# A change to a kernel

A Trainium2 kernel in Tile for eight cores. Each change is traced through the code before it is run; then its result is given, and at the end why.

## The inputs

From the reference program:

~~~python
D_MODEL = 1024
BATCH = 1
SEQ = 1024
DEPTH = 1
N_ATT_HEADS = 8
ATT_HEAD_DIM = 128
ATT_WIDTH = N_ATT_HEADS * ATT_HEAD_DIM
KV_RANK = 256
IDX_HEADS = 8
IDX_DIM = 64
TOPK_MAX = 256
Q_BLOCK = 128
SSM_EXPAND = 2
D_INNER = SSM_EXPAND * D_MODEL
SSM_HEAD_DIM = 64
N_SSM_HEADS = D_INNER // SSM_HEAD_DIM
N_SSM_GROUPS = 4
HEADS_PER_GROUP = N_SSM_HEADS // N_SSM_GROUPS
D_STATE = 128
CONV_WIDTH = 4
CONV_DIM = D_INNER + 2 * N_SSM_GROUPS * D_STATE
CHUNK = 128
D_FF = 4 * D_MODEL
N_MOD = 6
EPS = 1e-6
IN_SPLITS = (ATT_WIDTH, KV_RANK, IDX_HEADS * IDX_DIM, IDX_DIM, IDX_HEADS,
             D_INNER, CONV_DIM, N_SSM_HEADS, D_MODEL, D_MODEL)
D_IN_PROJ = ATT_WIDTH + KV_RANK + IDX_HEADS * IDX_DIM + IDX_DIM + IDX_HEADS + D_INNER + CONV_DIM + N_SSM_HEADS + 2 * D_MODEL
kernel_name = "hybrid_dsa_ssd_adaln_block"
_drawn_inputs = setup_float32
def setup_float32(seed: int = 0) -> dict:
    key = jax.random.key(0)
    ks = jax.random.split(key, 24)
    L = DEPTH
    def nrm(k, shape, scale):
        return jax.random.normal(k, shape, jnp.float32) * scale
    dt_init = jnp.exp(jax.random.uniform(ks[12], (L, N_SSM_HEADS), jnp.float32,
                                         minval=math.log(1e-3), maxval=math.log(1e-1)))
    dt_bias = dt_init + jnp.log(-jnp.expm1(-dt_init))
    a_log = jnp.log(jax.random.uniform(ks[13], (L, N_SSM_HEADS), jnp.float32, minval=1.0, maxval=16.0))
    return {
        "x": nrm(ks[0], (BATCH, SEQ, D_MODEL), 1.0),
        "c": nrm(ks[1], (BATCH, D_MODEL), 1.0),
        "ada_w": nrm(ks[2], (L, D_MODEL, N_MOD * D_MODEL), D_MODEL ** -0.5),
        "ada_b": nrm(ks[3], (L, N_MOD * D_MODEL), 0.02),
        "norm_g": 1.0 + nrm(ks[4], (L, 4, D_MODEL), 0.05),
        "w_in": nrm(ks[5], (L, D_MODEL, D_IN_PROJ), D_MODEL ** -0.5),
        "kv_norm_g": 1.0 + nrm(ks[6], (L, KV_RANK), 0.05),
        "kidx_norm_g": 1.0 + nrm(ks[7], (L, IDX_DIM), 0.05),
        "w_uk": nrm(ks[8], (L, KV_RANK, N_ATT_HEADS, ATT_HEAD_DIM), KV_RANK ** -0.5),
        "w_uv": nrm(ks[9], (L, KV_RANK, N_ATT_HEADS, ATT_HEAD_DIM), KV_RANK ** -0.5),
        "conv_w": nrm(ks[10], (L, CONV_WIDTH, CONV_DIM), CONV_WIDTH ** -0.5),
        "conv_b": nrm(ks[11], (L, CONV_DIM), 0.02),
        "dt_bias": dt_bias,
        "a_log": a_log,
        "d_skip": 1.0 + nrm(ks[14], (L, N_SSM_HEADS), 0.1),
        "ssm_norm_g": 1.0 + nrm(ks[15], (L, D_INNER), 0.05),
        "w_o_att": nrm(ks[16], (L, ATT_WIDTH, D_MODEL), ATT_WIDTH ** -0.5),
        "w_o_ssd": nrm(ks[17], (L, D_INNER, D_MODEL), D_INNER ** -0.5),
        "w_out": nrm(ks[18], (L, D_MODEL, D_MODEL), D_MODEL ** -0.5),
        "w_up": nrm(ks[19], (L, D_MODEL, D_FF), D_MODEL ** -0.5),
        "w_down": nrm(ks[20], (L, D_FF, D_MODEL), D_FF ** -0.5),
    }
def setup_float32(seed=0):
    import zlib
    import numpy as np
    out = dict(_drawn_inputs(seed))
    spreads = {}
    factors = {'kv_norm_g': 4.764,
     'kidx_norm_g': 6.945,
     'conv_b': 23.885,
     'd_skip': 24.314,
     'ssm_norm_g': 7.73}
    for name, (base, spread) in spreads.items():
        noise = np.random.default_rng([zlib.crc32(name.encode()), seed]).standard_normal(out[name].shape)
        drawn = base * np.exp(spread * noise) if base else spread * noise
        out[name] = __import__('jax').numpy.asarray(drawn.astype(out[name].dtype))
    for name, factor in factors.items():
        out[name] = (out[name] * factor).astype(out[name].dtype)
    return out
def setup_inputs():
    return {k: jnp.asarray(v).astype(jnp.bfloat16) for k, v in setup_float32(0).items()}
~~~

## The kernel

This version passes the check below. Parts that the changes do not touch are left out, as marked.

~~~python
from concourse import mybir
import concourse.bass as bass
BF = mybir.dt.bfloat16
F32 = mybir.dt.float32
F16 = mybir.dt.float16
AX = mybir.AxisListType
ALU = mybir.AluOpType
ACT = mybir.ActivationFunctionType
EIGHT = ("core_a", "core_b", "hbm")
RG = [list(range(8))]
EPS = 1e-6
NEG = -30000.0
BIG = 59904.0
NA, NB = 7, 14
HD = mybir.dt.bfloat16
C_KV, C_QI, C_Z, C_XS, C_B, C_C, C_DT, C_GA, C_GS = 1024, 1280, 1864, 3912, 5960, 6472, 6984, 7016, 8040
def input_shard_spec():
    return {
        "x": (None, EIGHT, None),
        "c": (None, EIGHT),
        "ada_w": (None, EIGHT, None),
        "w_uk": (None, None, EIGHT, None),
        "w_uv": (None, None, EIGHT, None),
        "dt_bias": (None, EIGHT),
        "a_log": (None, EIGHT),
        "d_skip": (None, EIGHT),
    }
def kernel(tc, ins, outs):
    nc = tc.nc
    V, S, P, T, SP = nc.vector, nc.scalar, nc.gpsimd, nc.tensor, nc.sync
    pid = nc.partition_id()
    grp = pid // 2
    def dep(inst, on, why="order"):
        tc.add_manual_dep(
            inst.ins, on.ins.name,
            mybir.DependencyInfo(mybir.DependencyClass.Sync, mybir.DependencyReason.DATA),
            reason=why,
        )
    def coll(out, in_, stream=None, **kw):
        with tc.collective(replica_groups=RG, shared_outs=[out], sems=1, stream=stream) as cc:
            (r,) = cc.sems
            inc = cc.remote_dma_broadcast_einops(out, in_, remote_sem=r, **kw)
            cc.wait_inc(r, inc, acquire=[out])
    AG = dict(repeat="R p f -> S p R f")
    A2A = dict(rearrange="R p S f -> S p R f")
    from contextlib import ExitStack
    es = ExitStack()
    with es:
# ... lines 49 to 52 left out
        def big(n=1024, dt=F32):
            return pp.tile([128, n], dt, tag="big", bufs=2, name="big")
        def small(n=512, dt=F32):
            return pp.tile([128, n], dt, tag="small", bufs=4, name="small")
        def C(shape, dt, name):
            return cpool.tile(shape, dt, name=name)
        TAGS = {"rowb": "hT", "aE": "yv", "aT": "unsel", "mg": "kve", "mT": "msk", "xn": "qT", "h2T": "kT",
# ... lines 60 to 62 left out
        BUFS = {"raw": 2, "prT": 2, "k1": 4, "y1": 2}
        def A(shape, dt, name, bufs=1):
            tag = TAGS.get(name, name)
            return apool.tile(shape, dt, name=name, tag=tag, bufs=BUFS.get(tag, bufs))
        def ring(name):
            return wpool.tile([128, 8224], BF, tag="w", name=name)
# ... lines 69 to 73 left out
        xt = C([128, 1024], BF, "xt")
# ... lines 75 to 96 left out
        early = ring("early")
        hold = [None]
        identf = C([128, 128], F32, "identf")
        P.memset(identf[:], 0.0)
        P.affine_select(out=identf[:], in_=identf[:], compare_op=ALU.not_equal, fill=1.0, base=0,
                        pattern=[[-1, 128]], channel_multiplier=1)
        ident = C([128, 128], BF, "ident")
        V.tensor_copy(ident[:], identf[:])
        eps = C([128, 1], F32, "eps")
# ... lines 106 to 109 left out
        P.affine_select(out=tri[:], in_=ones[:], compare_op=ALU.is_ge, fill=0.0, base=0,
                        pattern=[[1, 128]], channel_multiplier=-1)
        strict = C([128, 128], F16, "strict")
        P.affine_select(out=strict[:], in_=ones[:], compare_op=ALU.is_gt, fill=0.0, base=0,
                        pattern=[[-1, 128]], channel_multiplier=1)
        wide = A([128, 1920], BF, "wide")
        V.memset(wide[:], BIG)
        P.affine_select(out=wide[:], in_=wide[:], compare_op=ALU.is_ge, fill=-BIG, base=896,
                        pattern=[[-1, 1920]], channel_multiplier=1)
# ... lines 119 to 132 left out
        def ada_part(wt, nt, first, **kw):
            ps = small()
            for i in range(nt):
                w, o = wt[i // 16], (i % 16) * 128
                T.matmul(ps[:, 2 * i:2 * i + 2], w[:, o:o + 128], chl[:], start=True, stop=True)
            mine = C([128, nt], F32, "amine%d" % first)
            red = V.tensor_reduce(mine[:], ps[:, 0:2 * nt].rearrange("p (t two) -> p t two", two=2), axis=AX.X, op=ALU.add)
            every = C([128, 8, nt], F32, "aevery%d" % first)
            coll(every[:], mine[:], **AG, **kw)
            return every, red
        def ada_sum(every, nt, first):
            res = C([128, nt], F32, "mod%d" % first)
            V.tensor_reduce(res[:], every[:].rearrange("p r f -> p f r"), axis=AX.X, op=ALU.add)
            V.tensor_tensor(res[:], res[:], cols[:, first:first + nt], op=ALU.add)
            return res
# ... lines 148 to 159 left out
        cols = C([128, 96], F32, "cols")
        V.tensor_copy(cols[:], pc[:, 0:96])
        def newton(ss, n, name):
            t = C([128, n], F32, name)
            xx = C([128, n], F32, name + "x")
            ti = C([128, n], mybir.dt.int32, name + "i")
            V.tensor_scalar(xx[:], ss, EPS, None, op0=ALU.add)
            V.tensor_scalar(ti[:], xx[:].bitcast(mybir.dt.int32), 1, None, op0=ALU.arith_shift_right)
            V.tensor_scalar(t[:].bitcast(mybir.dt.int32), ti[:], -1.0, float(0x5F3759DF), op0=ALU.mult, op1=ALU.add)
            u = C([128, n], F32, name + "u")
            for _ in range(3):
                V.tensor_tensor(u[:], t[:], t[:], op=ALU.mult)
                V.tensor_tensor(u[:], u[:], xx[:], op=ALU.mult)
                V.tensor_scalar(u[:], u[:], -0.5, 1.5, op0=ALU.mult, op1=ALU.add)
                V.tensor_tensor(t[:], t[:], u[:], op=ALU.mult)
            return t
        def rsq(ss, n, name):
            t = C([128, n], F32, name)
            S.activation(t[:], ss, ACT.Sqrt, bias=eps[:])
            V.reciprocal(t[:], t[:])
            return t
        def jk():
            return A([128, 1024], BF, "junk")
        junk = jk()
# ... lines 184 to 230 left out
        V.tensor_reduce(qsc[:, 0:1], pqi[:], axis=AX.X, op=ALU.max, apply_absolute_value=True)
        V.tensor_reduce(qsc[:, 1:2], pki[:, 64:72], axis=AX.X, op=ALU.max, apply_absolute_value=True)
        V.tensor_scalar(qsc[:, 0:2], qsc[:, 0:2], 1e-20, None, op0=ALU.max)
        V.reciprocal(qsc[:, 2:4], qsc[:, 0:2])
        V.tensor_scalar(qsc[:, 2:3], qsc[:, 2:3], 1.0 / 64, None, op0=ALU.mult)
        qit = A([128, 512], BF, "qit")
        S.activation(qit[:], pqi[:], ACT.Identity, scale=qsc[:, 2:3])
        wix = C([128, 8], F32, "wix")
        V.tensor_scalar(wix[:], pki[:, 64:72], qsc[:, 3:4], None, op0=ALU.mult)
        pt = small(512, BF)
        for j in range(4):
            T.transpose(pt[:, j * 128:(j + 1) * 128], qit[:, j * 128:(j + 1) * 128], ident[:])
        qiT = C([128, 4, 128], BF, "qiT")
        V.tensor_copy(qiT[:].rearrange("p j t -> p (j t)"), pt[:])
        dw = A([128, 8, 128], F16, "dw")
        for h in range(8):
            V.tensor_scalar(dw[:, h], ident[:], wix[:, h:h + 1], None, op0=ALU.mult)
        cwc = C([128, 4, 5], F32, "cwc")
        pcw = small(32, BF)
        for i in range(4):
            T.transpose(pcw[:, i * 8:i * 8 + 5], cw[:, i * 128:(i + 1) * 128], ident[0:5, 0:5])
        V.tensor_copy(cwc[:], pcw[:, 0:32].rearrange("p (i e) -> p i e", e=8)[:, :, 0:5])
        dI = C([128, 4, 128], BF, "dI")
        sz = early[:, 4096:6144].rearrange("p (c f) -> p c f", c=8)
        dtr = C([128, 8, 4], F32, "dtr")
        marks = {}
        def g_z():
            for c in range(8):
                ps = small()
                for k in range(8):
                    T.matmul(ps[:, 0:260], hT[:, c, k, :], w2z[:, k, :], start=k == 0, stop=k == 7)
                marks[c] = S.activation(sz[:, c], ps[:, 0:256], ACT.Silu)
                S.activation(dtr[:, c], ps[:, 256:260], ACT.Identity)
                yield
        xbcT = early[:, 0:4096].rearrange("p (i t) -> p i t", i=4)
        cdiag = [A([128, 2, 4, 128], BF, "cdiag") for _ in range(2)]
        for i in (2, 3, 0, 1):
            for tp in range(4):
                V.tensor_scalar(cdiag[i // 2][:, i % 2, tp], ident[:], cwc[:, i, tp:tp + 1], None, op0=ALU.mult)
        for h in range(4):
            P.tensor_scalar(dI[:, h], identf[:], hp[:, 2, h:h + 1], None, op0=ALU.mult)
        def g_xbc():
            later = None
# ... lines 274 to 278 left out
                def conv(j, i=i, raw=raw):
                    ps = small()
                    for tp in range(4):
                        T.matmul(ps[:], cdiag[i // 2][:, i % 2, tp], raw[:, 1 + tp + j * 512:1 + tp + (j + 1) * 512], start=tp == 0, stop=tp == 3)
                    S.activation(xbcT[:, i, j * 512:(j + 1) * 512], ps[:], ACT.Silu, bias=cwc[:, i, 4:5])
# ... lines 284 to 296 left out
        for _ in range(4):
            next(gz)
        hist = [marks[0], marks[1]]
        def paced(out, in_, on=None):
            d = SP.dma_start(out, in_)
            dep(d, hist[-2])
            if on is not None:
                dep(d, on)
            hist.append(d)
            return d
        paced(w2[:, :, 0:128], w_in[:, :, bass.ds(grp * 128 + C_B, 128)])
        paced(w2[:, :, 128:256], w_in[:, :, bass.ds(grp * 128 + C_C, 128)])
# ... lines 309 to 313 left out
        wuv = C([128, 2, 128], BF, "wuv")
        paced(wuv[:], ins["w_uv"][0].rearrange("(k p) h d -> p k (h d)", p=128))
        paced(w2[:, :, 772:900], w_in[:, :, bass.ds(pid * 128 + C_GA, 128)])
        paced(w2[:, :, 900:1028], w_in[:, :, bass.ds(pid * 128 + C_GS, 128)])
        segr = ring("segr")
        segs = segr[:, 0:4096].bitcast(F16).rearrange("p (c h l) -> p c h l", c=8, h=4)
        ada1 = [early[:, 6144:8192], segr[:, 4096:6144]]
        for i in range(2):
            paced(ada1[i], ins["ada_w"][0][:, 2048 + 2048 * i:4096 + 2048 * i])
        def wchunk(src, on=None):
            t = ring("w")[:, 0:8192].rearrange("p (k n) -> p k n", k=8)
            for q in range(4):
                paced(t[:, 2 * q:2 * q + 2], src[:, 2 * q:2 * q + 2], on if q == 0 else None)
            return t
        wos = ins["w_o_ssd"][0].rearrange("(j k p) n -> j p k n", p=128, k=8)
        w_os = [wchunk(wos[j]) for j in range(2)]
        w_oa = wchunk(ins["w_o_att"][0].rearrange("(k p) n -> p k n", p=128))
        wup = ins["w_up"][0].rearrange("(k p) (j n) -> j p k n", p=128, n=1024)
        wdn = ins["w_down"][0].rearrange("(j k p) n -> j p k n", p=128, k=8)
        acc = big()
        pend = []
        def accum():
            h, j, r = pend.pop(0)
            T.matmul(acc[:, j * 512:(j + 1) * 512], dw[:, h], r[:], start=h == 0, stop=h == 7)
# ... lines 338 to 354 left out
        for _ in gz:
# ... lines 356 to 372 left out
        def bisect(mid, i):
            V.tensor_scalar(msk[:], yv[:], mid, 0.0, op0=ALU.is_gt, op1=ALU.add, accum_out=bs[:, 2:3])
            V.tensor_scalar(bs[:, 2:3], bs[:, 2:3], 255.5, 0.5, op0=ALU.is_ge, op1=ALU.subtract)
            V.scalar_tensor_tensor(mid, bs[:, 2:3], w17[:, i:i + 1], mid, op0=ALU.mult, op1=ALU.add)
        gx = g_xbc()
        dA = C([128, 8, 4], F32, "dA")
        dA16 = C([128, 8, 4], F16, "dA16")
        ecs = C([128, 3, 8, 4], F32, "ecs")
        for i in range(4):
            bisect(bs[:, 0:1], i)
        V.tensor_tensor(dtr[:], dtr[:], hp[:, 0, :].unsqueeze(1).broadcast_to([128, 8, 4]), op=ALU.add)
        V.tensor_scalar(na[:], dtr2, -1.0, None, op0=ALU.mult)
        V.tensor_tensor(na[:], na[:], dtr2, op=ALU.min)
        S.activation(na[:], na[:], ACT.Exp)
        expa = C([128, 4], F32, "expa")
        S.activation(expa[:], hp[:, 1, :], ACT.Exp)
        next(gx)
        S.activation(na[:], na[:], ACT.Ln, bias=1.0)
        for i in range(4, NA):
            bisect(bs[:, 0:1], i)
            if i == 5:
                V.scalar_tensor_tensor(dts[:].rearrange("p c h -> p (c h)"), dtr2, 0.0, na[:], op0=ALU.max, op1=ALU.add)
                V.tensor_scalar(lnd[:], dts[:], 1e-37, None, op0=ALU.max)
                S.activation(lnd[:], lnd[:], ACT.Ln)
                V.scalar_tensor_tensor(dA[:], dts[:], -1.0, expa[:].unsqueeze(1).broadcast_to([128, 8, 4]), op0=ALU.mult, op1=ALU.mult)
                V.tensor_scalar(dA16[:], dA[:], -60000.0, None, op0=ALU.max)
        for c in range(8):
            P.tensor_tensor(segs[:, c], tri[:].unsqueeze(1).broadcast_to([128, 4, 128]),
                            dA16[:, c].unsqueeze(2).broadcast_to([128, 4, 128]), op=ALU.mult)
        for _ in gx:
            pass
        V.tensor_tensor(mx[:, 3:4], mx[:, 1:2], bs[:, 0:1], op=ALU.add)
        V.scalar_tensor_tensor(yv[:], acc[:], mx[:, 3:4], cm[:], op0=ALU.subtract, op1=ALU.min)
        for i in range(NA, NB):
            bisect(bs[:, 1:2], i)
        lohi = C([128, 3], F32, "lohi")
        V.scalar_tensor_tensor(lohi[:, 0:1], w17[:, NB - 1:NB], -1.5, bs[:, 1:2], op0=ALU.mult, op1=ALU.add)
        V.scalar_tensor_tensor(lohi[:, 1:2], w17[:, NB - 1:NB], 1.5, bs[:, 1:2], op0=ALU.mult, op1=ALU.add)
        V.tensor_scalar(msk[:], yv[:], lohi[:, 1:2], 0.0, op0=ALU.is_gt, op1=ALU.add, accum_out=lohi[:, 2:3])
        ge = A([128, 1024], BF, "ge")
        V.tensor_scalar(ge[:], yv[:], lohi[:, 0:1], None, op0=ALU.is_gt)
        V.tensor_scalar(lohi[:, 2:3], lohi[:, 2:3], -1.0, 256.5, op0=ALU.mult, op1=ALU.add)
        tie = A([128, 2, 1024], F16, "tie")
        pre, band = tie[:, 0], tie[:, 1]
        V.tensor_tensor_scan(pre, ge[:], msk[:], 0.0, op0=ALU.add, op1=ALU.subtract)
        V.tensor_tensor(band, ge[:], msk[:], op=ALU.subtract)
        V.tensor_scalar(pre, pre, lohi[:, 2:3], None, op0=ALU.is_lt)
        V.tensor_tensor(band, band, pre, op=ALU.mult)
        unsel = A([128, 1024], BF, "unsel")
        une = V.tensor_tensor(unsel[:], msk[:], band, op=ALU.is_equal)
        maskE = ring("maskE")[:, 0:8192].rearrange("p (r t) -> p r t", r=8)
        coll(maskE, unsel[:], stream="b", **AG)
        qT = A([128, 1024], BF, "qT")
        kT = A([128, 1024], BF, "kT")
        vv = A([128, 8, 128], BF, "vv")
        gm = [None]
        def g_fill():
            for j in range(2):
                ps = small()
                for k in range(8):
                    T.matmul(ps[:], w2q[:, k, :], hT[:, 4 * j:4 * j + 4, k, :], start=k == 0, stop=k == 7)
                    if k == 3:
                        yield
                S.activation(qT[:, j * 512:(j + 1) * 512], ps[:], ACT.Identity, scale=128.0 ** -0.5)
                yield
            for j in range(2):
                ps = small()
                for r in range(2):
                    T.matmul(ps[:], wuk[:, r], kve[:, 4 * j:4 * j + 4, r, :], start=r == 0, stop=r == 1)
                S.activation(kT[:, j * 512:(j + 1) * 512], ps[:], ACT.Identity)
                yield
            for j in range(2):
                ps = small()
                for b in range(4):
                    for r in range(2):
                        T.matmul(ps[:, b * 128:(b + 1) * 128], kve[:, 4 * j + b, r, :], wuv[:, r], start=r == 0, stop=r == 1)
                S.activation(vv[:, 4 * j:4 * j + 4].rearrange("p b d -> p (b d)"), ps[:], ACT.Identity)
                yield
            marks["ev1"], _ = ada_part(ada1, 32, 16, stream="b")
            gm[0] = segr[:, 6144:8192].rearrange("p (c f) -> p c f", c=8)
            for c in range(8):
                ps = small()
                for k in range(8):
                    T.matmul(ps[:, 0:256], hT[:, c, k, :], w2g[:, k, :], start=k == 0, stop=k == 7)
                S.activation(gm[0][:, c], ps[:, 0:256], ACT.Tanh, scale=0.5)
                yield
        state = A([128, 4, 64], F32, "state")
        pcs = small()
        for m, lh in enumerate((tri, strict, ones)):
            T.matmul(pcs[:, m * 32:(m + 1) * 32], lh[:], dA16[:].rearrange("p c h -> p (c h)"), start=True, stop=True)
        S.activation(ecs[:].rearrange("p m c h -> p (m c h)"), pcs[:, 0:96], ACT.Exp)
        w_end = C([128, 8, 4], F32, "w_end")
        stbs = {}
        cv = {}
        def bc(t):
            return t.unsqueeze(2).broadcast_to([128, 4, 64])
        def ssd_a(c):
            cs = slice(c * 128, (c + 1) * 128)
            pxt = small(512, BF)
            for i in (2, 0, 1):
                T.transpose(pxt[:, i * 128:(i + 1) * 128], xbcT[:, i, cs], ident[:])
            xtok = A([128, 384], BF, "xtok", bufs=2)
            S.activation(xtok[:], pxt[:, 0:384], ACT.Identity)
            xv = xtok[:, 0:256].rearrange("p (h e) -> p h e", e=64)
            xd = A([128, 4, 64], BF, "xd", bufs=2)
            P.tensor_tensor(xd[:], xv, bc(w_end[:, c]), op=ALU.mult)
            pseg = small()
            T.matmul(pseg[:], strict[:], segs[:, c].rearrange("p h l -> p (h l)"), start=True, stop=True)
            dec = A([128, 4, 128], BF, "dec")
            for h in range(4):
                S.activation(dec[:, h], pseg[:, h * 128:(h + 1) * 128], ACT.Exp, bias=lnd[:, c, h:h + 1])
            pcb = small()
            T.matmul(pcb[:, 0:128], xbcT[:, 2, cs], xbcT[:, 3, cs], start=True, stop=True)
            cbm = A([128, 128], BF, "cbm", bufs=2)
            V.tensor_tensor(cbm[:], pcb[:, 0:128], tri[:], op=ALU.mult)
            V.tensor_tensor(dec[:], dec[:], cbm[:].unsqueeze(1).broadcast_to([128, 4, 128]), op=ALU.mult)
            cv[c] = (xtok, xv, xd, dec)
        def ssd_s(c):
            xtok, xv, xd, dec = cv[c]
            pst = small()
            T.matmul(pst[:, 0:256], xtok[:, 256:384], xd[:].rearrange("p h e -> p (h e)"), start=True, stop=True)
            pv = pst[:, 0:256].rearrange("p (h e) -> p h e", e=64)
            if c == 0:
                V.tensor_copy(state[:], pv)
            else:
                V.tensor_tensor(state[:], state[:], pv, op=ALU.add)
            stbs[c + 1] = A([128, 256], BF, "stb", bufs=2)
            S.activation(stbs[c + 1][:], state[:].rearrange("p h e -> p (h e)"), ACT.Identity)
            if c < 6:
                P.tensor_tensor(state[:], state[:], bc(ecs[:, 2, c + 1]), op=ALU.mult)
        def ssd_b(c):
            cs = slice(c * 128, (c + 1) * 128)
            xtok, xv, xd, dec = cv[c]
            py = small()
            if c > 0:
                T.matmul(py[:, 256:512], xbcT[:, 3, cs], stbs[c][:], start=True, stop=True)
            for h in range(4):
                T.matmul(py[:, h * 64:(h + 1) * 64], dec[:, h], xv[:, h], start=True, stop=False)
                T.matmul(py[:, h * 64:(h + 1) * 64], dI[:, h], xv[:, h], start=False, stop=True)
            if c > 0:
                y1 = A([128, 4, 64], F32, "y1", bufs=2)
                V.tensor_tensor(y1[:], py[:, 256:512].rearrange("p (h e) -> p h e", e=64), bc(ecs[:, 0, c]), op=ALU.mult)
                y1f = y1[:].rearrange("p h e -> p (h e)")
                V.tensor_tensor(y1f, y1f, py[:, 0:256], op=ALU.add)
                P.tensor_tensor(sz[:, c], y1f, sz[:, c], op=ALU.mult)
            else:
                V.tensor_tensor(sz[:, c], py[:, 0:256], sz[:, c], op=ALU.mult)
        V.tensor_tensor(w_end[:], ecs[:, 1], dts[:], op=ALU.mult)
        am = A([128, 8, 128], BF, "am")
        sm = C([128, 8, 3], F32, "sm")
        prs = {}
        lastexp = [None]
        def att_a(b):
            n = 128 * (b + 1)
            ps = big()
            for o in range(0, n, 512):
                e = min(n, o + 512)
                T.matmul(ps[:, o:e], qT[:, b * 128:(b + 1) * 128], kT[:, o:e], start=True, stop=False)
                T.matmul(ps[:, o:e], negI[:], maskE[:, b, o:e], start=False, stop=True)
            V.tensor_reduce(sm[:, b, 0:1], ps[:, 0:n], axis=AX.X, op=ALU.max, negate=True)
            pr = A([128, 1028], BF, "pr")
            lastexp[0] = S.activation(pr[:, 0:n], ps[:, 0:n], ACT.Exp, bias=sm[:, b, 0:1], accum_out=sm[:, b, 1:2])
            prs[b] = pr
        prTs = {}
        def att_t(b):
            n = 128 * (b + 1)
            ptp = small(1024, BF)
            for i in range(b + 1):
                T.transpose(ptp[:, i * 128:(i + 1) * 128], prs[b][:, i * 128:(i + 1) * 128], ident[:])
            prTs[b] = A([128, 1024], BF, "prT")
            if b % 2:
                S.activation(prTs[b][:, 0:n], ptp[:, 0:n], ACT.Identity)
            else:
                V.tensor_copy(prTs[b][:, 0:n], ptp[:, 0:n])
        def att_v(b):
            po = small()
            for i in range(b + 1):
                T.matmul(po[:, 0:128], prTs[b][:, i * 128:(i + 1) * 128], vv[:, i], start=i == 0, stop=i == b)
            V.reciprocal(sm[:, b, 2:3], sm[:, b, 1:2])
            S.activation(am[:, b], po[:, 0:128], ACT.Identity, scale=sm[:, b, 2:3])
        fill = g_fill()
        def f(n):
            for _ in range(n):
                next(fill, None)
        f(4)
        ssd_a(0)
        f(2)
        for c in range(8):
            if c < 7:
                ssd_a(c + 1)
                f(1)
                ssd_s(c)
            f(1)
            ssd_b(c)
        f(100)
        yE = A([128, 8, 256], BF, "yE")
        coll(yE[:], sz, **A2A)
        gE = A([128, 8, 256], BF, "gE")
        coll(gE[:], gm[0], **A2A)
        def rowbc(v):
            ps = big()
            for k in range(8):
                T.matmul(ps[:, k * 128:(k + 1) * 128], rowv[:, v, k:k + 1].broadcast_to([128, 128]), identf[:], start=True, stop=True)
            S.activation(rowb[:, v], ps[:], ACT.Identity)
        junk = jk()
        ssg = C([128, 4], F32, "ssg")
        yT = early[:, 0:2048].rearrange("p (k t) -> p k t", k=16)
        pbh = []
        def g_wos():
            yEf = yE[:].rearrange("p r f -> p (r f)")
            for g in range(4):
                S.activation(junk[:, 0:512], yE[:, 2 * g:2 * g + 2].rearrange("p r f -> p (r f)"), ACT.Square, scale=512.0 ** -0.5, accum_out=ssg[:, g:g + 1])
            yield
            rig = newton(ssg[:], 4, "rig")
            for g in range(4):
                V.tensor_scalar(yE[:, 2 * g:2 * g + 2], yE[:, 2 * g:2 * g + 2], rig[:, g:g + 1], None, op0=ALU.mult)
            yield
            for q in range(4):
                ps = small(512, BF)
                for k in range(4):
                    T.transpose(ps[:, k * 128:(k + 1) * 128], yEf[:, (4 * q + k) * 128:(4 * q + k + 1) * 128], ident[:])
                V.tensor_tensor(yT[:, 4 * q:4 * q + 4], ps[:].rearrange("p (k t) -> p k t", t=128),
                                cols[:, 80 + 4 * q:84 + 4 * q].unsqueeze(2).broadcast_to([128, 4, 128]), op=ALU.mult)
                if q % 2:
                    yield
            pb = [small(), small()]
            pbh.extend(pb)
            for k in range(16):
                for j in range(2):
                    T.matmul(pb[j][:], yT[:, k], w_os[k // 8][:, k % 8, j * 512:(j + 1) * 512], start=k == 0, stop=k == 15)
                if k % 4 == 3:
                    yield
        wos_steps = g_wos()
        def w(n):
            for _ in range(n):
                next(wos_steps, None)
        mod1 = ada_sum(marks["ev1"], 32, 16)
        G2 = C([128, 8], F32, "G2")
        V.scalar_tensor_tensor(G2[:], mod1[:, 16:24], 1.0, cols[:, 64:72], op0=ALU.add, op1=ALU.mult)
        rowv = C([128, 2, 8], F32, "rowv")
        V.tensor_tensor(rowv[:, 0], mod1[:, 0:8], cols[:, 56:64], op=ALU.mult)
        V.tensor_tensor(rowv[:, 1], mod1[:, 24:32], cols[:, 72:80], op=ALU.mult)
        att_a(7)
        for b in range(6, -3, -1):
            if b >= 0:
                att_a(b)
            if b + 2 <= 7:
                att_v(b + 2)
            if b + 1 >= 0:
                att_t(b + 1)
            if b in (4, 3):
                w(1)
            if b in (1, 0):
                w(2)
        aE = A([128, 8, 128], BF, "aE")
        coll(aE[:], am[:], stream="b", **A2A)
        rowb = A([128, 2, 1024], F32, "rowb")
        rowbc(0)
        rowbc(1)
        w(10)
        dsq = C([128, 1], F32, "dsq")
        dep(S.activation(dsq[:], eps[:], ACT.Sqrt), lastexp[0])
        V.tensor_scalar(gE[:], gE[:], 0.5, 0.5, op0=ALU.mult, op1=ALU.add)
        w_ot = wchunk(ins["w_out"][0].rearrange("(k p) n -> p k n", p=128))
        wu = [None] * 4
        wd = [None] * 4
        order = [("u", 0), ("u", 1), ("d", 0), ("u", 2), ("d", 1), ("u", 3), ("d", 2), ("d", 3)]
        for kind, j in order:
            if kind == "u":
                wu[j] = wchunk(wup[j])
            else:
                wd[j] = wchunk(wdn[j])
        brs = A([128, 8, 128], F32, "brs")
        for j in range(2):
            V.tensor_tensor(brs[:, 4 * j:4 * j + 4], pbh[j][:].rearrange("p (r t) -> p r t", t=128), gE[:, 4 * j:4 * j + 4, 128:256], op=ALU.mult)
        def transpose8(src, name, evac):
            dst = A([128, 8, 128], BF, name)
            for q in range(2):
                ps = small(512, BF)
                for k in range(4):
                    T.transpose(ps[:, k * 128:(k + 1) * 128], src[:, (4 * q + k) * 128:(4 * q + k + 1) * 128], ident[:])
                evac(dst, ps, q)
            return dst
        def plain(dst, ps, q):
            o = dst[:, 4 * q:4 * q + 4].rearrange("p k t -> p (k t)")
            if q == 0:
                V.tensor_copy(o, ps[:])
            else:
                S.activation(o, ps[:], ACT.Identity)
        def proj(lhsT, w):
            ps = big()
            for k in range(8):
                for j in range(2):
                    T.matmul(ps[:, j * 512:(j + 1) * 512], lhsT[:, k], w[:, k, j * 512:(j + 1) * 512], start=k == 0, stop=k == 7)
            return ps
        aT = transpose8(aE[:].rearrange("p r f -> p (r f)"), "aT", plain)
        pa = proj(aT, w_oa)
        mg = A([128, 8, 128], BF, "mg")
        pav = pa[:].rearrange("p (r t) -> p r t", t=128)
        V.tensor_tensor(pav, pav, gE[:, :, 0:128], op=ALU.mult)
        V.tensor_tensor(mg[:], pav, brs[:], op=ALU.add)
        mT = transpose8(mg[:].rearrange("p r t -> p (r t)"), "mT", plain)
        py = proj(mT, w_ot)
        ss1 = C([128, 3], F32, "ss1")
        S.activation(junk[:], py[:], ACT.Square, scale=1.0 / 32, accum_out=ss1[:, 0:1])
        ri1 = rsq(ss1[:, 0:1], 1, "ri1")
        x1 = A([128, 1024], F32, "x1")
        V.scalar_tensor_tensor(x1[:], py[:], ri1[:], rowb[:, 0], op0=ALU.mult, op1=ALU.mult)
        V.tensor_tensor(x1[:], x1[:], xt[:], op=ALU.add)
        S.activation(junk[:], x1[:], ACT.Square, scale=1.0 / 32, accum_out=ss1[:, 1:2])
        ri2 = rsq(ss1[:, 1:2], 1, "ri2")
        xn = A([128, 1024], BF, "xn")
        V.tensor_scalar(xn[:], x1[:], ri2[:], None, op0=ALU.mult)
        def modev(dst, ps, q):
            for k in range(4):
                kk = 4 * q + k
                if k % 2 == 0:
                    V.tensor_scalar(dst[:, kk], ps[:, k * 128:(k + 1) * 128], G2[:, kk:kk + 1], mod1[:, 8 + kk:9 + kk], op0=ALU.mult, op1=ALU.add)
                else:
                    S.activation(dst[:, kk], ps[:, k * 128:(k + 1) * 128], ACT.Identity, bias=mod1[:, 8 + kk:9 + kk], scale=G2[:, kk:kk + 1])
        h2T = transpose8(xn[:], "h2T", modev)
        pd = big()
        uT = [None] * 4
        for kind, j in order:
            if kind == "u":
                uT[j] = A([128, 8, 128], BF, "uT", bufs=2)
                for q in range(2):
                    ps = small()
                    for f in range(4):
                        for k in range(8):
                            T.matmul(ps[:, f * 128:(f + 1) * 128], wu[j][:, k, (4 * q + f) * 128:(4 * q + f + 1) * 128], h2T[:, k],
                                     start=k == 0, stop=k == 7)
                    rl2 = A([128, 512], BF, "rl2", bufs=2)
                    S.activation(rl2[:], ps[:], ACT.Relu)
                    V.tensor_tensor(uT[j][:, 4 * q:4 * q + 4].rearrange("p f t -> p (f t)"), rl2[:], rl2[:], op=ALU.mult)
            else:
                for k in range(8):
                    for n in range(2):
                        T.matmul(pd[:, n * 512:(n + 1) * 512], uT[j][:, k], wd[j][:, k, n * 512:(n + 1) * 512],
                                 start=j == 0 and k == 0, stop=j == 3 and k == 7)
        S.activation(junk[:], pd[:], ACT.Square, scale=1.0 / 32, accum_out=ss1[:, 2:3])
        ri3 = rsq(ss1[:, 2:3], 1, "ri3")
        o32 = rowb[:, 1]
        V.scalar_tensor_tensor(o32, pd[:], ri3[:], rowb[:, 1], op0=ALU.mult, op1=ALU.mult)
        ob = A([128, 1024], BF, "ob")
        V.tensor_tensor(ob[:], o32, x1[:], op=ALU.add)
        oE = ring("oE")[:, 0:8192].rearrange("p (r t) -> p r t", r=8)
        coll(oE, ob[:], **AG)
        SP.dma_start(outs[0][0].rearrange("(r p) f -> p r f", p=128), oE)
~~~

## The check

Each version is built for the chip and then run in the instruction-level simulator with its race detector on. The run must end, and the outputs must be finite and agree with the reference within bounds. A version can fail by a data race, a semaphore race, a deadlock, NaN or inf, wrong values, a read of memory that it has not written, or a refusal by the build. The simulator fills memory that was never written with NaN and refuses most reads of bytes that still belong to an earlier tile. Tile gives a tile its slot at its first write; tiles of one tag take their slots in the order in which the code first writes them, while other ready work may be reordered; a deadlock over slots is found when the kernel is built.

## Change 1, to the kernel above

~~~diff
--- before.py
+++ after.py
@@ -251,7 +251,8 @@
             T.transpose(pcw[:, i * 8:i * 8 + 5], cw[:, i * 128:(i + 1) * 128], ident[0:5, 0:5])
         V.tensor_copy(cwc[:], pcw[:, 0:32].rearrange("p (i e) -> p i e", e=8)[:, :, 0:5])
         dI = C([128, 4, 128], BF, "dI")
-        sz = early[:, 4096:6144].rearrange("p (c f) -> p c f", c=8)
+        szx = early[:, 4096:6160].rearrange("p (c f) -> p c f", c=8)
+        sz = szx[:, :, 0:256]
         dtr = C([128, 8, 4], F32, "dtr")
         marks = {}
         def g_z():
@@ -317,7 +318,7 @@
         paced(w2[:, :, 900:1028], w_in[:, :, bass.ds(pid * 128 + C_GS, 128)])
         segr = ring("segr")
         segs = segr[:, 0:4096].bitcast(F16).rearrange("p (c h l) -> p c h l", c=8, h=4)
-        ada1 = [early[:, 6144:8192], segr[:, 4096:6144]]
+        ada1 = [early[:, 6160:8208], segr[:, 4096:6144]]
         for i in range(2):
             paced(ada1[i], ins["ada_w"][0][:, 2048 + 2048 * i:4096 + 2048 * i])
         def wchunk(src, on=None):
@@ -383,10 +384,10 @@
         V.tensor_tensor(dtr[:], dtr[:], hp[:, 0, :].unsqueeze(1).broadcast_to([128, 8, 4]), op=ALU.add)
         V.tensor_scalar(na[:], dtr2, -1.0, None, op0=ALU.mult)
         V.tensor_tensor(na[:], na[:], dtr2, op=ALU.min)
+        next(gx)
         S.activation(na[:], na[:], ACT.Exp)
         expa = C([128, 4], F32, "expa")
         S.activation(expa[:], hp[:, 1, :], ACT.Exp)
-        next(gx)
         S.activation(na[:], na[:], ACT.Ln, bias=1.0)
         for i in range(4, NA):
             bisect(bs[:, 0:1], i)
@@ -425,7 +426,6 @@
         qT = A([128, 1024], BF, "qT")
         kT = A([128, 1024], BF, "kT")
         vv = A([128, 8, 128], BF, "vv")
-        gm = [None]
         def g_fill():
             for j in range(2):
                 ps = small()
@@ -449,14 +449,18 @@
                 S.activation(vv[:, 4 * j:4 * j + 4].rearrange("p b d -> p (b d)"), ps[:], ACT.Identity)
                 yield
             marks["ev1"], _ = ada_part(ada1, 32, 16, stream="b")
-            gm[0] = segr[:, 6144:8192].rearrange("p (c f) -> p c f", c=8)
+            yield
+        gm = segr[:, 6144:8192].rearrange("p (c f) -> p c f", c=8)
+        def g_gate():
             for c in range(8):
                 ps = small()
                 for k in range(8):
                     T.matmul(ps[:, 0:256], hT[:, c, k, :], w2g[:, k, :], start=k == 0, stop=k == 7)
-                S.activation(gm[0][:, c], ps[:, 0:256], ACT.Tanh, scale=0.5)
+                S.activation(gm[:, c], ps[:, 0:256], ACT.Tanh, scale=0.5)
                 yield
         state = A([128, 4, 64], F32, "state")
+        junk = jk()
+        ysq = C([128, 8], F32, "ysq")
         pcs = small()
         for m, lh in enumerate((tri, strict, ones)):
             T.matmul(pcs[:, m * 32:(m + 1) * 32], lh[:], dA16[:].rearrange("p c h -> p (c h)"), start=True, stop=True)
@@ -497,9 +501,11 @@
             else:
                 V.tensor_tensor(state[:], state[:], pv, op=ALU.add)
             stbs[c + 1] = A([128, 256], BF, "stb", bufs=2)
-            S.activation(stbs[c + 1][:], state[:].rearrange("p h e -> p (h e)"), ACT.Identity)
+            P.tensor_copy(stbs[c + 1][:], state[:].rearrange("p h e -> p (h e)"))
             if c < 6:
                 P.tensor_tensor(state[:], state[:], bc(ecs[:, 2, c + 1]), op=ALU.mult)
+        def ssd_q(c):
+            S.activation(junk[:, 0:256], sz[:, c], ACT.Square, scale=512.0 ** -0.5, accum_out=ysq[:, c:c + 1])
         def ssd_b(c):
             cs = slice(c * 128, (c + 1) * 128)
             xtok, xv, xd, dec = cv[c]
@@ -540,10 +546,7 @@
             for i in range(b + 1):
                 T.transpose(ptp[:, i * 128:(i + 1) * 128], prs[b][:, i * 128:(i + 1) * 128], ident[:])
             prTs[b] = A([128, 1024], BF, "prT")
-            if b % 2:
-                S.activation(prTs[b][:, 0:n], ptp[:, 0:n], ACT.Identity)
-            else:
-                V.tensor_copy(prTs[b][:, 0:n], ptp[:, 0:n])
+            V.tensor_copy(prTs[b][:, 0:n], ptp[:, 0:n])
         def att_v(b):
             po = small()
             for i in range(b + 1):
@@ -556,83 +559,77 @@
                 next(fill, None)
         f(4)
         ssd_a(0)
-        f(2)
+        f(100)
+        def att(i):
+            b = 7 - i
+            if 0 <= b:
+                att_a(b)
+        def att2(i):
+            b = 7 - i
+            if b + 2 <= 7:
+                att_v(b + 2)
+            if 0 <= b + 1 <= 7:
+                att_t(b + 1)
         for c in range(8):
             if c < 7:
                 ssd_a(c + 1)
-                f(1)
                 ssd_s(c)
-            f(1)
+            att(c)
             ssd_b(c)
-        f(100)
-        yE = A([128, 8, 256], BF, "yE")
-        coll(yE[:], sz, **A2A)
+            if c > 0:
+                ssd_q(c - 1)
+            att2(c)
+        ssd_q(7)
+        V.tensor_copy(szx[:, :, 256], ysq[:])
+        V.tensor_tensor(szx[:, :, 257], ysq[:], szx[:, :, 256], op=ALU.subtract)
+        yE = A([128, 8, 258], BF, "yE")
+        coll(yE[:], szx, **A2A)
+        gg = g_gate()
+        next(gg)
+        att2(8)
+        next(gg)
+        att2(9)
+        aE = A([128, 8, 128], BF, "aE")
+        coll(aE[:], am[:], stream="b", **A2A)
+        for _ in gg:
+            pass
         gE = A([128, 8, 256], BF, "gE")
-        coll(gE[:], gm[0], **A2A)
-        def rowbc(v):
-            ps = big()
-            for k in range(8):
-                T.matmul(ps[:, k * 128:(k + 1) * 128], rowv[:, v, k:k + 1].broadcast_to([128, 128]), identf[:], start=True, stop=True)
-            S.activation(rowb[:, v], ps[:], ACT.Identity)
-        junk = jk()
-        ssg = C([128, 4], F32, "ssg")
-        yT = early[:, 0:2048].rearrange("p (k t) -> p k t", k=16)
-        pbh = []
-        def g_wos():
-            yEf = yE[:].rearrange("p r f -> p (r f)")
-            for g in range(4):
-                S.activation(junk[:, 0:512], yE[:, 2 * g:2 * g + 2].rearrange("p r f -> p (r f)"), ACT.Square, scale=512.0 ** -0.5, accum_out=ssg[:, g:g + 1])
-            yield
-            rig = newton(ssg[:], 4, "rig")
-            for g in range(4):
-                V.tensor_scalar(yE[:, 2 * g:2 * g + 2], yE[:, 2 * g:2 * g + 2], rig[:, g:g + 1], None, op0=ALU.mult)
-            yield
-            for q in range(4):
-                ps = small(512, BF)
-                for k in range(4):
-                    T.transpose(ps[:, k * 128:(k + 1) * 128], yEf[:, (4 * q + k) * 128:(4 * q + k + 1) * 128], ident[:])
-                V.tensor_tensor(yT[:, 4 * q:4 * q + 4], ps[:].rearrange("p (k t) -> p k t", t=128),
-                                cols[:, 80 + 4 * q:84 + 4 * q].unsqueeze(2).broadcast_to([128, 4, 128]), op=ALU.mult)
-                if q % 2:
-                    yield
-            pb = [small(), small()]
-            pbh.extend(pb)
-            for k in range(16):
-                for j in range(2):
-                    T.matmul(pb[j][:], yT[:, k], w_os[k // 8][:, k % 8, j * 512:(j + 1) * 512], start=k == 0, stop=k == 15)
-                if k % 4 == 3:
-                    yield
-        wos_steps = g_wos()
-        def w(n):
-            for _ in range(n):
-                next(wos_steps, None)
+        coll(gE[:], gm, stream="c", **A2A)
+        dsq = C([128, 1], F32, "dsq")
+        dep(S.activation(dsq[:], eps[:], ACT.Sqrt), lastexp[0])
         mod1 = ada_sum(marks["ev1"], 32, 16)
         G2 = C([128, 8], F32, "G2")
         V.scalar_tensor_tensor(G2[:], mod1[:, 16:24], 1.0, cols[:, 64:72], op0=ALU.add, op1=ALU.mult)
         rowv = C([128, 2, 8], F32, "rowv")
         V.tensor_tensor(rowv[:, 0], mod1[:, 0:8], cols[:, 56:64], op=ALU.mult)
         V.tensor_tensor(rowv[:, 1], mod1[:, 24:32], cols[:, 72:80], op=ALU.mult)
-        att_a(7)
-        for b in range(6, -3, -1):
-            if b >= 0:
-                att_a(b)
-            if b + 2 <= 7:
-                att_v(b + 2)
-            if b + 1 >= 0:
-                att_t(b + 1)
-            if b in (4, 3):
-                w(1)
-            if b in (1, 0):
-                w(2)
-        aE = A([128, 8, 128], BF, "aE")
-        coll(aE[:], am[:], stream="b", **A2A)
+        rvh = C([128, 2, 2, 8], BF, "rvh")
+        V.tensor_copy(rvh[:, 0], rowv[:])
+        V.tensor_tensor(rvh[:, 1], rowv[:], rvh[:, 0], op=ALU.subtract)
         rowb = A([128, 2, 1024], F32, "rowb")
-        rowbc(0)
-        rowbc(1)
-        w(10)
-        dsq = C([128, 1], F32, "dsq")
-        dep(S.activation(dsq[:], eps[:], ACT.Sqrt), lastexp[0])
-        V.tensor_scalar(gE[:], gE[:], 0.5, 0.5, op0=ALU.mult, op1=ALU.add)
+        def rowbc(v):
+            ps = big()
+            for k in range(8):
+                for e in range(2):
+                    T.matmul(ps[:, k * 128:(k + 1) * 128], rvh[:, e, v, k:k + 1].broadcast_to([128, 128]), ident[:], start=e == 0, stop=e == 1)
+            S.activation(rowb[:, v], ps[:], ACT.Identity)
+        ssg = C([128, 4], F32, "ssg")
+        yT = early[:, 0:2048].rearrange("p (k t) -> p k t", k=16)
+        V.tensor_reduce(ssg[:], yE[:, :, 256:258].rearrange("p (g e) o -> p g e o", e=2), axis=AX.XY, op=ALU.add)
+        rig = newton(ssg[:], 4, "rig")
+        for g in range(4):
+            V.tensor_scalar(yE[:, 2 * g:2 * g + 2, 0:256], yE[:, 2 * g:2 * g + 2, 0:256], rig[:, g:g + 1], None, op0=ALU.mult)
+        for q in range(4):
+            ps = small(512, BF)
+            for k in range(4):
+                kk = 4 * q + k
+                T.transpose(ps[:, k * 128:(k + 1) * 128], yE[:, kk // 2, (kk % 2) * 128:(kk % 2 + 1) * 128], ident[:])
+            V.tensor_tensor(yT[:, 4 * q:4 * q + 4], ps[:].rearrange("p (k t) -> p k t", t=128),
+                            cols[:, 80 + 4 * q:84 + 4 * q].unsqueeze(2).broadcast_to([128, 4, 128]), op=ALU.mult)
+        pb = [small(), small()]
+        for k in range(16):
+            for j in range(2):
+                T.matmul(pb[j][:], yT[:, k], w_os[k // 8][:, k % 8, j * 512:(j + 1) * 512], start=k == 0, stop=k == 15)
         w_ot = wchunk(ins["w_out"][0].rearrange("(k p) n -> p k n", p=128))
         wu = [None] * 4
         wd = [None] * 4
@@ -642,9 +639,10 @@
                 wu[j] = wchunk(wup[j])
             else:
                 wd[j] = wchunk(wdn[j])
+        V.tensor_scalar(gE[:], gE[:], 0.5, 0.5, op0=ALU.mult, op1=ALU.add)
         brs = A([128, 8, 128], F32, "brs")
         for j in range(2):
-            V.tensor_tensor(brs[:, 4 * j:4 * j + 4], pbh[j][:].rearrange("p (r t) -> p r t", t=128), gE[:, 4 * j:4 * j + 4, 128:256], op=ALU.mult)
+            V.tensor_tensor(brs[:, 4 * j:4 * j + 4], pb[j][:].rearrange("p (r t) -> p r t", t=128), gE[:, 4 * j:4 * j + 4, 128:256], op=ALU.mult)
         def transpose8(src, name, evac):
             dst = A([128, 8, 128], BF, name)
             for q in range(2):
@@ -659,30 +657,41 @@
                 V.tensor_copy(o, ps[:])
             else:
                 S.activation(o, ps[:], ACT.Identity)
+        def half(t, j):
+            return t[:, j * 512:(j + 1) * 512]
         def proj(lhsT, w):
-            ps = big()
-            for k in range(8):
-                for j in range(2):
-                    T.matmul(ps[:, j * 512:(j + 1) * 512], lhsT[:, k], w[:, k, j * 512:(j + 1) * 512], start=k == 0, stop=k == 7)
+            ps = [small(), small()]
+            for j in range(2):
+                for k in range(8):
+                    T.matmul(ps[j][:], lhsT[:, k], half(w[:, k], j), start=k == 0, stop=k == 7)
             return ps
+        def norm2(tiles, name):
+            ss = C([128, 3], F32, name + "s")
+            for j in range(2):
+                S.activation(junk[:, 0:512], tiles[j], ACT.Square, scale=1.0 / 32, accum_out=ss[:, j:j + 1])
+            V.tensor_tensor(ss[:, 2:3], ss[:, 0:1], ss[:, 1:2], op=ALU.add)
+            return rsq(ss[:, 2:3], 1, name)
         aT = transpose8(aE[:].rearrange("p r f -> p (r f)"), "aT", plain)
         pa = proj(aT, w_oa)
         mg = A([128, 8, 128], BF, "mg")
-        pav = pa[:].rearrange("p (r t) -> p r t", t=128)
-        V.tensor_tensor(pav, pav, gE[:, :, 0:128], op=ALU.mult)
-        V.tensor_tensor(mg[:], pav, brs[:], op=ALU.add)
+        for j in range(2):
+            pav = pa[j][:].rearrange("p (r t) -> p r t", t=128)
+            V.tensor_tensor(pav, pav, gE[:, 4 * j:4 * j + 4, 0:128], op=ALU.mult)
+            V.tensor_tensor(mg[:, 4 * j:4 * j + 4], pav, brs[:, 4 * j:4 * j + 4], op=ALU.add)
+        rowbc(0)
+        rowbc(1)
         mT = transpose8(mg[:].rearrange("p r t -> p (r t)"), "mT", plain)
         py = proj(mT, w_ot)
-        ss1 = C([128, 3], F32, "ss1")
-        S.activation(junk[:], py[:], ACT.Square, scale=1.0 / 32, accum_out=ss1[:, 0:1])
-        ri1 = rsq(ss1[:, 0:1], 1, "ri1")
         x1 = A([128, 1024], F32, "x1")
-        V.scalar_tensor_tensor(x1[:], py[:], ri1[:], rowb[:, 0], op0=ALU.mult, op1=ALU.mult)
-        V.tensor_tensor(x1[:], x1[:], xt[:], op=ALU.add)
-        S.activation(junk[:], x1[:], ACT.Square, scale=1.0 / 32, accum_out=ss1[:, 1:2])
-        ri2 = rsq(ss1[:, 1:2], 1, "ri2")
+        for j in range(2):
+            V.tensor_tensor(half(x1, j), py[j][:], half(rowb[:, 0], j), op=ALU.mult)
+        ri1 = norm2([py[0][:], py[1][:]], "ri1")
+        for j in range(2):
+            V.scalar_tensor_tensor(half(x1, j), half(x1, j), ri1[:], half(xt, j), op0=ALU.mult, op1=ALU.add)
+        ri2 = norm2([half(x1, 0), half(x1, 1)], "ri2")
         xn = A([128, 1024], BF, "xn")
-        V.tensor_scalar(xn[:], x1[:], ri2[:], None, op0=ALU.mult)
+        for j in range(2):
+            V.tensor_scalar(half(xn, j), half(x1, j), ri2[:], None, op0=ALU.mult)
         def modev(dst, ps, q):
             for k in range(4):
                 kk = 4 * q + k
@@ -691,13 +700,13 @@
                 else:
                     S.activation(dst[:, kk], ps[:, k * 128:(k + 1) * 128], ACT.Identity, bias=mod1[:, 8 + kk:9 + kk], scale=G2[:, kk:kk + 1])
         h2T = transpose8(xn[:], "h2T", modev)
-        pd = big()
+        pd = [small(), small()]
         uT = [None] * 4
         for kind, j in order:
             if kind == "u":
                 uT[j] = A([128, 8, 128], BF, "uT", bufs=2)
                 for q in range(2):
-                    ps = small()
+                    ps = big(512)
                     for f in range(4):
                         for k in range(8):
                             T.matmul(ps[:, f * 128:(f + 1) * 128], wu[j][:, k, (4 * q + f) * 128:(4 * q + f + 1) * 128], h2T[:, k],
@@ -706,16 +715,16 @@
                     S.activation(rl2[:], ps[:], ACT.Relu)
                     V.tensor_tensor(uT[j][:, 4 * q:4 * q + 4].rearrange("p f t -> p (f t)"), rl2[:], rl2[:], op=ALU.mult)
             else:
-                for k in range(8):
-                    for n in range(2):
-                        T.matmul(pd[:, n * 512:(n + 1) * 512], uT[j][:, k], wd[j][:, k, n * 512:(n + 1) * 512],
-                                 start=j == 0 and k == 0, stop=j == 3 and k == 7)
-        S.activation(junk[:], pd[:], ACT.Square, scale=1.0 / 32, accum_out=ss1[:, 2:3])
-        ri3 = rsq(ss1[:, 2:3], 1, "ri3")
+                for n in range(2):
+                    for k in range(8):
+                        T.matmul(pd[n][:], uT[j][:, k], half(wd[j][:, k], n), start=j == 0 and k == 0, stop=j == 3 and k == 7)
         o32 = rowb[:, 1]
-        V.scalar_tensor_tensor(o32, pd[:], ri3[:], rowb[:, 1], op0=ALU.mult, op1=ALU.mult)
+        for j in range(2):
+            V.tensor_tensor(half(o32, j), pd[j][:], half(rowb[:, 1], j), op=ALU.mult)
+        ri3 = norm2([pd[0][:], pd[1][:]], "ri3")
         ob = A([128, 1024], BF, "ob")
-        V.tensor_tensor(ob[:], o32, x1[:], op=ALU.add)
+        for j in range(2):
+            V.scalar_tensor_tensor(half(ob, j), half(o32, j), ri3[:], half(x1, j), op0=ALU.mult, op1=ALU.add)
         oE = ring("oE")[:, 0:8192].rearrange("p (r t) -> p r t", r=8)
         coll(oE, ob[:], **AG)
         SP.dma_start(outs[0][0].rearrange("(r p) f -> p r f", p=128), oE)
~~~

### Trace

1. The hunks, in order.
   - `szx` is `early[:, 4096:6160]` viewed as 8 x 258, and `sz` is its first 256 columns. `ada1[0]` moves to 6160:8208.
   - `next(gx)` moves ahead of the two Exps. `gm` becomes a plain view of `segr`, and the gate matmuls move into `g_gate`.
   - `junk` is taken earlier, `ysq` is new, and the `stb` copy goes from ScalarE to GpSimd. `ssd_q` squares `sz`, and `att_t` always copies on VectorE.
   - Attention is interleaved with the SSD loop. `yE` is 258 wide, and `gE` is sent on stream "c" after `aE`.
   - `rowbc` uses a bf16 hi/lo pair, `rvh`. The wos block is straight code, and its norm comes from the sent sums.
   - `proj`, `pd` and the norms are split in halves on `small`. The up-projection uses `big(512)`.

2. Bounds in `early`. The ring tile has 8224 columns. `szx` takes 8*258 = 2064 columns, so 4096+2064 = 6160, where `ada1[0]` starts; it ends at 8208 < 8224. Chunk 7 covers 4096+1806 = 5902 to 6157, and its two extra columns are 6158 and 6159. The view leaves `xbcT` at 0:4096 alone. Every byte of `szx` is written before the send: 0:256 by Silu in `g_z` and then by `ssd_b`, column 256 by `tensor_copy`, column 257 by the subtract. No unwritten byte goes out.

3. Does the sum of squares mean the same? `ssd_q(c)` squares 256 columns with scale 512^-0.5, so `ysq[:, c]` is that core's share of a 512-wide mean for 128 tokens. The exchange carries it with chunk c to the core that owns those tokens. The reduce groups `(g e)` with e=2 and sums the two cores and hi plus lo over XY, giving [128, 4] in fp32. The old code squared `yE[:, 2g:2g+2]` with the same scale. The value agrees to about the square of bf16's rounding, and the output is fp32.

4. Order of the squares. `ssd_b(c)` writes `sz[:, c]` on GpSimd (VectorE for c=0), and `ssd_q(c-1)` reads on ScalarE one trip later; `ssd_q(7)` follows the loop. These are tile accesses, so the cross-engine waits are generated. `tensor_copy(szx[:, :, 256], ysq[:])` comes after all eight accumulators.

5. The attention loop by hand.
   - c=0: `att_a(7)`; `att2(0)` has b+2=9 and b+1=8, so nothing.
   - c=1: `att_a(6)`, then `att_t(7)`.
   - c=2: `att_a(5)`, `att_v(7)`, `att_t(6)`.
   - c=7: `att_a(0)`, `att_v(2)`, `att_t(1)`.
   - `att2(8)`: `att_v(1)`, `att_t(0)`. `att2(9)`: `att_v(0)`; b+1 = -1 is excluded by `0 <= b + 1`.

   All eight blocks of `am` are written before the `aE` send. The sequence of `pr` and `prT` tiles is the old one.

6. Are `qT`, `kT`, `vv` ready? `g_fill` yields 4 for q, 2 for k, 2 for v and 1 after `ada_part`, nine in all. `f(4)` and `f(100)` exhaust it before the loop, and `marks["ev1"]` is set there too. The q group left open at k==3 is finished within `f(4)`, because its second yield comes next.

7. Can the PSUM slots deadlock? `big` has two slots of two banks and `small` four of one: 8 banks. `acc` is last read before the mask is built. In a trip, `small` is taken by `pxt`, `pseg`, `pcb`, `pst`, `py`, `po`, `ptp`, each evacuated by an instruction near its producer. The tightest case is `pseg`, whose release writes `dec`. If `dec` had one slot, `dec(c+1)` would wait for `ssd_b(c)`, which needs `py`. While `pseg` and `pst` are held, `pcb` drains to `cbm`, so `py` finds a slot. The three waits do not form a cycle. Of PSUM, `att_a` in between needs only `big`; it also needs `maskE` and `pr`.

8. Late PSUM. `pb` holds two `small` slots from the wos matmuls to `brs`; nothing between them takes a third. `pa` and `py` take two each, and their readers precede the next pair. `pd` holds two to the end, and the up-projection now uses `big(512)`, so two `small` slots stay unused. `pd[n]` starts at j=0, k=0 and stops at j=3, k=7, one bank per n, so no other `start` clears its bits; the Trainium skill's PSUM page says the clear covers the bank.

9. Is `rowbc` legal and right? Each 128-column piece is a closed pair: e=0 with start, e=1 with stop. A later start in the bank clears bits but not data, by the same page, so finished pieces survive. The stationary operand has column step 0; the TensorE page puts fast weight load at steps from -1,023 to 1,024, which includes 0. Both operands are bf16, and hi plus lo restores `rowv` closely. `rvh[:, 0]` is written before the subtract reads it.

10. Does `rowb` overwrite a live `hT`? They share a tag. `for _ in gg` finishes all gate reads of `hT` before the first write of `rowb` in `rowbc(0)`, after `mg`. The slot is free by then in code order. `aE` takes the tag of `yv`, whose last readers are the mask lines.

11. GpSimd copy: `state` and `stb` are SBUF, fp32 to bf16, and the PSUM read of `pst` stays on VectorE. The following in-place multiply of `state` has a write-after-read that is tracked. The same partitions belong to the same Q7 core.

12. `junk` is now alive from `ssd_q(0)` to the end. Its tag mapping sits in the left-out lines 60 to 62, so whether a tile of the SSD loop shares it cannot be read. The printed maps show none. The first slice of `g_xbc` is partly left out as well; in the printed part, its Silu conv does not touch `na` or `expa`.

13. Collectives. Stream "b" carries `maskE`, `ev1`, `aE` in order, the default carries `yE`, and "c" carries `gE`. Each has its own semaphore and shared output. All cores run the same order, and `maskE` on one core waits on nothing issued after it, so `att_a(7)` at the head of TensorE's queue is not blocked for ever. The Trainium skill does not say what a third stream needs.

14. Tail algebra. `x1 = py*rowb0`, then `x1*ri1 + xt`; `ob = (pd*rowb1)*ri3 + x1`. The factors match the old ones. `norm2` adds two half sums. Each VectorE instruction has at most one PSUM input. The transpose index `kk // 2`, `(kk % 2)*128` reproduces the flat order of 256-wide rows. `pb`, `half`, `gm` and `rvh` are all bound before use, and no printed `pbh`, `gm[0]` or `ss1` remains.

15. Weighing: no fault follows from the printed lines. What is left open is the tag of `junk` and the third stream. The riskiest new access is the widened `szx` send beside `ada1[0]`, closed by `early[:, 6160:8208]` within 8224 columns and by the two writes of columns 256 and 257. The forecast is a pass.

Verdict before the run: it passes the check (chance of passing: 83 in 100).

### Result

The version passed the check.

## Why change 1 passed

A near version produced NaN or inf:

~~~text
concourse.bass_interp.WorkerFailure: Worker process crashed during simulation: 1 (exit code 1), 2 (exit code 1), 3 (exit code 1), 4 (exit code 1), 5 (exit code 1), 6 (exit code 1), 7 (exit code 1), 8 (exit code 1)
Worker 1 raised bass_rust.NonfiniteError: early_137 has 4 nan elements, 0.012112403100775194%
(The other workers' errors are in this exception's `raised`, and on stderr.)
~~~

From that version to this one:

~~~diff
--- before.py
+++ after.py
@@ -461,4 +461,5 @@
         state = A([128, 4, 64], F32, "state")
         junk = jk()
+        ysq = C([128, 8], F32, "ysq")
         pcs = small()
         for m, lh in enumerate((tri, strict, ones)):
@@ -505,5 +506,5 @@
                 P.tensor_tensor(state[:], state[:], bc(ecs[:, 2, c + 1]), op=ALU.mult)
         def ssd_q(c):
-            S.activation(junk[:, 0:256], sz[:, c], ACT.Square, scale=512.0 ** -0.5, accum_out=szx[:, c, 256:258].bitcast(F32))
+            S.activation(junk[:, 0:256], sz[:, c], ACT.Square, scale=512.0 ** -0.5, accum_out=ysq[:, c:c + 1])
         def ssd_b(c):
             cs = slice(c * 128, (c + 1) * 128)
@@ -580,4 +581,6 @@
             att2(c)
         ssd_q(7)
+        V.tensor_copy(szx[:, :, 256], ysq[:])
+        V.tensor_tensor(szx[:, :, 257], ysq[:], szx[:, :, 256], op=ALU.subtract)
         yE = A([128, 8, 258], BF, "yE")
         coll(yE[:], szx, **A2A)
@@ -613,6 +616,5 @@
         ssg = C([128, 4], F32, "ssg")
         yT = early[:, 0:2048].rearrange("p (k t) -> p k t", k=16)
-        yq = yE[:, :, 256:258].bitcast(F32).rearrange("p (g e) o -> p g (e o)", e=2)
-        V.tensor_reduce(ssg[:], yq, axis=AX.X, op=ALU.add)
+        V.tensor_reduce(ssg[:], yE[:, :, 256:258].rearrange("p (g e) o -> p g e o", e=2), axis=AX.XY, op=ALU.add)
         rig = newton(ssg[:], 4, "rig")
         for g in range(4):
~~~

The fragile spot is the per-token sum of squares that rides in two bf16 columns of `early`. The near version wrote it there as raw fp32 bits: `accum_out=szx[:, c, 256:258].bitcast(F32)`. One bf16 column then holds the low half of an fp32 word. Those 16 bits are mantissa, and some patterns read as bf16 NaN although the sum is finite.

The message fits: 4 / 0.00012112403 = 33024 = 128 x 258, one chunk `szx[:, c]`, which is what the exchange sends to one receiver. The reader is likely the send `coll(yE[:], szx, **A2A)`, though the message names only `early_137`. That the check read the bytes as bf16 follows from the count: 258 elements in a row are 2-byte elements.

Here `ysq` keeps the sums in fp32. `V.tensor_copy(szx[:, :, 256], ysq[:])` rounds them to bf16, and `V.tensor_tensor(szx[:, :, 257], ysq[:], szx[:, :, 256], op=ALU.subtract)` stores the remainder, so both columns are ordinary finite bf16 numbers. The reduction over `axis=AX.XY` into fp32 `ssg` adds the halves back for two cores per group.

The near version's fault looks like the checker's alone: a same-dtype copy moves bytes, and `yq` bitcast them back. That is not run on a chip.

The trace in hindsight. Steps 2 and 3 decided it: all 2064 columns of `szx` are written, and "hi plus lo" restores the sums (5902 to 6157, then 6158 and 6159, recounted). The trace stopped at written bytes and precision. It did not ask whether each 16-bit value is finite when read as bf16, the risk that the near run shows.

Step 12 left the tag of `junk` open behind left-out lines, step 7 argued from "If `dec` had one slot", and step 13 found no rule for a third stream. The pass settles, for the build and simulator, that none of these deadlocks or races here. It settles nothing about the chip.

To carry over. When a change carries fp32 values inside a bf16 buffer, check that each 16-bit column is a finite bf16 number at every read in that type, and not only that its bytes are written and bitcast back later.
